# A change to a kernel

A Trainium2 kernel in Tile for eight cores. Each change is traced through the code before it is run; then its result is given, and at the end why.

## The inputs

From the reference program:

~~~python
D_MODEL = 1024
BATCH = 1
SEQ = 256
DEPTH = 1
N_META = 16
S5_GROUP = 16
S5_GROUPS = 32
S5_WIDTH = S5_GROUP * S5_GROUPS
S5_STATE = 64
DT_MIN = 0.001
DT_MAX = 0.1
HG_HEADS = 4
HG_HEAD_DIM = 128
HG_WIDTH = HG_HEADS * HG_HEAD_DIM
CHUNK = 64
N_BRANCH = 2
IN_WIDTH = S5_WIDTH + 4 * HG_WIDTH + N_BRANCH * D_MODEL
IN_SPLITS = (S5_WIDTH, S5_WIDTH + HG_WIDTH, S5_WIDTH + 2 * HG_WIDTH,
             S5_WIDTH + 3 * HG_WIDTH, S5_WIDTH + 4 * HG_WIDTH)
N_EXPERTS = 32
TOP_K = 4
D_EXPERT = D_MODEL
SWIGLU_ALPHA = 1.702
SWIGLU_LIMIT = 7.0
MOE_BLOCK = 256
EPS = 1e-6
kernel_name = "hybrid_s5_hgrn2_moe_meta"
~~~

The reference program's inputs, by name, type and shape, before any split over the cores:

~~~text
x: bfloat16 [1, 256, 1024]
meta_tokens: bfloat16 [16, 1024]
norm1_gain: bfloat16 [1, 1024]
w_in: bfloat16 [1, 1024, 4608]
s5_lambda_re: bfloat16 [1, 32, 64]
s5_lambda_im: bfloat16 [1, 32, 64]
s5_log_dt: bfloat16 [1, 32]
s5_b_re: bfloat16 [1, 32, 64, 16]
s5_b_im: bfloat16 [1, 32, 64, 16]
s5_c_re: bfloat16 [1, 32, 16, 64]
s5_c_im: bfloat16 [1, 32, 16, 64]
s5_d: bfloat16 [1, 32, 16]
s5_w_glu: bfloat16 [1, 512, 512]
hgrn_lb_logits: bfloat16 [2, 512]
hgrn_norm_gain: bfloat16 [1, 512]
w_branch_s5: bfloat16 [1, 512, 1024]
w_branch_hgrn: bfloat16 [1, 512, 1024]
w_out: bfloat16 [1, 1024, 1024]
norm2_gain: bfloat16 [1, 1024]
w_router: bfloat16 [1, 1024, 32]
b_router: bfloat16 [1, 32]
w_gate_up: bfloat16 [1, 32, 1024, 2048]
b_gate_up: bfloat16 [1, 32, 2048]
w_down: bfloat16 [1, 32, 1024, 1024]
b_down: bfloat16 [1, 32, 1024]
final_norm_gain: bfloat16 [1024]
~~~

## The kernel

This version passes the check below. Parts that the changes do not touch are left out, as marked.

~~~python
import contextlib
import math
import numpy as np
import concourse.bass as bass
from concourse.libnrt import PhysicalAddress, get_dma_mask_from_physical, logical_to_physical_core_id
from concourse import mybir
ALL = ("core_a", "core_b", "hbm")
F32 = mybir.dt.float32
BF16 = mybir.dt.bfloat16
I32 = mybir.dt.int32
U8 = mybir.dt.uint8
AF = mybir.ActivationFunctionType
OP = mybir.AluOpType
AX = mybir.AxisListType
CAP = 64
REST = 256 - CAP
RING1 = 11
RING2 = 4
T = 272
MAGIC = 12582912.0
TWO_PI = 6.2831845
SEGS = ((64, 0), (32, 512), (32, 768))
NSEG = len(SEGS)
GATHER = dict(repeat="R (q s) f -> S (R q) s f", sizes={"s": 8})
# ... lines 25 to 45 left out
def _tables():
# ... lines 47 to 56 left out
    f32 = np.concatenate(cols, 1)
    return f32, off
def kernel(tc, ins, outs):
    nc = tc.nc
# ... lines 61 to 63 left out
    V, S, G, PE, SP = nc.vector, nc.scalar, nc.gpsimd, nc.tensor, nc.sync
    def act(out, in_, func, **kw):
        return S.activation(out, in_, func, **kw)
    def tt(out, a, b, op, eng=None):
        return (eng or V).tensor_tensor(out=out, in0=a, in1=b, op=op)
    def ts(out, a, s1, s2, op0, op1=None, eng=None):
        if op1 is None:
            return (eng or V).tensor_scalar(out=out, in0=a, scalar1=s1, scalar2=None, op0=op0)
        return (eng or V).tensor_scalar(out=out, in0=a, scalar1=s1, scalar2=s2, op0=op0, op1=op1)
    def stt(out, a, s, b, op0, op1, **kw):
        return V.scalar_tensor_tensor(out=out, in0=a, scalar=s, in1=b, op0=op0, op1=op1, **kw)
    es = contextlib.ExitStack()
    with es:
# ... lines 77 to 79 left out
        def ct(shape, dt, name):
            return cp.tile(shape, dt, name=name)
        def ps(shape, name, dt=F32):
            return pp.tile(shape, dt, name=name, tag="ps")
        y1all = ct([64, 8, 256], BF16, "y1all")
        p2all = ct([128, 8, 256], BF16, "p2all")
        mall = ct([128, 8, 256], BF16, "mall")
        h1all = ct([128, 8, 256], BF16, "h1all")
        lgall = ct([128, 8, 66], F32, "lgall")
        rsall = [ct([128, 8, 2 * w], BF16, f"rsall{q}") for q, (w, _) in enumerate(SEGS)]
        h2all = [ct([128, 8 + 2 * (q == NSEG - 1), w + 2], F32, f"h2all{q}") for q, (w, _) in enumerate(SEGS)]
        vx = ct([128, 3, 128], BF16, "vx")
        exch = [vx, y1all, p2all, mall, h1all, *rsall, *h2all, lgall]
        es.enter_context(tc.manual_schedule())
        cc = es.enter_context(
            tc.collective(
                replica_groups=[list(range(8))], shared_outs=[t[:] for t in exch], sems=6 + 2 * NSEG
            )
        )
        S.preload_act_table_set("exp_and_others")
# ... lines 100 to 104 left out
        xin = ins["x"][0].rearrange("(t p) c -> t p c", p=128)
        SP.dma_start(out=xr[:, 0], in_=xin[0])
        cf = ct([128, f32np.shape[1]], F32, "cf")
        SP.dma_start(out=xr[:, 1], in_=xin[1])
        wo = ct([128, 8, 128], BF16, "wo")
        SP.dma_start(out=wo[:], in_=ins["w_out"][0].rearrange("(p s) c -> p s c", s=8))
        gq = ct([20, 128], BF16, "gq")
        S.dma_start(out=gq[16:18], in_=ins["s5_lambda_re"][0].rearrange("(j g) p -> j (g p)", j=2))
        S.dma_start(out=gq[18:20], in_=ins["s5_lambda_im"][0].rearrange("(j g) p -> j (g p)", j=2))
        xm = ct([16, 1024], BF16, "xm")
        S.dma_start(out=xm[:], in_=ins["meta_tokens"][:, :])
        S.dma_start(out=gq[0:8], in_=ins["norm1_gain"][0].rearrange("(k p) -> k p", p=128))
        S.dma_start(out=gq[8:16], in_=ins["norm2_gain"][0].rearrange("(k p) -> k p", p=128))
        ldq = ct([2, 2], BF16, "ldq")
        G.dma_start(out=ldq[:], in_=ins["s5_log_dt"][0].rearrange("(j g) -> j g", j=2))
        wglu = ct([64, 8, 64], BF16, "wglu")
        G.dma_start(out=wglu[:], in_=ins["s5_w_glu"][0].rearrange("(p s) c -> p s c", s=8))
        G.dma_start(out=cf[:], in_=t_f32[:, :])
        pid = SP.partition_id()
        pidv = V.partition_id()
        hd = (pid // 2) * 128
        own = pid * 64
        oth = hd + 64 - (pid % 2) * 64
        def swap(dst, src, sem):
            for arm in tc.SwitchCoreId([mybir.EngineType.Pool], n=128):
                peer = PhysicalAddress.from_phys(logical_to_physical_core_id(arm.logical ^ 1))
                cc.remote_dma(
                    dst, src, remote_sem=cc.sems[sem], pid=peer.pnc, routing_id=peer.rid,
                    dma_engine_mask=get_dma_mask_from_physical(arm.pa.phys, peer.phys),
                )
            cc.wait_inc(cc.sems[sem], 16, acquire=[dst])
        def C(name):
            a, b = foff[name]
            return cf[:, a:b]
        esA = contextlib.ExitStack()
        sp = esA.enter_context(tc.sbuf_pool(name="work", bufs=1))
        def wt(shape, dt, name, tag=None):
            return sp.tile(shape, dt, name=name, tag=tag or name)
        wi = wt([128, 8, 768], BF16, "wi", tag="wi")
        win = ins["w_in"][0].rearrange("(k p) c -> p k c", p=128)
        segs = [
            (0, own, 64),
            (64, 2048 + own, 64),
            (256, 1024 + hd, 128),
            (128, 512 + hd, 128),
            (640, 1536 + oth, 64),
            (704, 1536 + own, 64),
            (384, 2560 + pid * 128, 128),
            (512, 3584 + pid * 128, 128),
        ]
        br = ct([128, 2, 16], BF16, "br")
        bi = ct([128, 2, 16], BF16, "bi")
        cr_ = ct([64, 64], BF16, "cr_")
        ci_ = ct([64, 64], BF16, "ci_")
        lbq = ct([2, 128], BF16, "lbq")
        for i, (c0, src, n) in enumerate(segs):
            SP.dma_start(out=wi[:, :, c0 : c0 + n], in_=win[:, :, bass.ds(src, n)])
            if i == 2:
                SP.dma_start(out=br[:], in_=ins["s5_b_re"][0].rearrange("(j g) p h -> (g p) j h", j=2))
                SP.dma_start(out=bi[:], in_=ins["s5_b_im"][0].rearrange("(j g) p h -> (g p) j h", j=2))
            if i == 4:
                SP.dma_start(out=cr_[:], in_=ins["s5_c_re"][0].rearrange("g h p -> (g h) p"))
                SP.dma_start(out=ci_[:], in_=ins["s5_c_im"][0].rearrange("g h p -> (g h) p"))
            if i == 2:
                SP.dma_start(out=lbq[:], in_=ins["hgrn_lb_logits"][:, bass.ds(hd, 128)])
        hown = ct([128, 2, 128], BF16, "hown")
        wb = ct([128, 8, 128], BF16, "wb")
        SP.dma_start(out=wb[0:64], in_=ins["w_branch_s5"][0].rearrange("(p s) c -> p s c", s=8))
        SP.dma_start(out=wb[64:128], in_=ins["w_branch_hgrn"][0].rearrange("(p s) c -> p s c", s=8))
        wr = ct([128, 32], BF16, "wr")
        g2o = ct([128, 1], BF16, "g2o")
# ... lines 176 to 181 left out
        def late_loads():
            G.dma_start(out=wr[:], in_=ins["w_router"][0])
            G.dma_start(out=row[:, 128:160], in_=ins["b_router"][0].rearrange("(o c) -> o c", o=1))
            G.dma_start(out=bgu[:], in_=ins["b_gate_up"][0].rearrange("e (j r) -> j e r", j=8))
            o = 0
            for w, c in SEGS:
                sl = bass.ds(pidg * w + c, w)
                G.dma_start(out=bdn[:, o : o + w], in_=ins["b_down"][0][:, sl])
                G.dma_start(out=row[:, o : o + w], in_=ins["final_norm_gain"][sl].rearrange("(o c) -> o c", o=1))
                o += w
        stream, slots = [], []
        def paced(dst, src):
            d = SP.dma_start(out=dst, in_=src)
            if len(stream) >= 4:
                tc.add_manual_dep(
                    d.ins,
                    stream[-4].ins.name,
                    mybir.DependencyInfo(mybir.DependencyClass.Sync, mybir.DependencyReason.DATA),
                    reason="pace",
                )
            stream.append(d)
        def load_slot(i, pool, tag):
            e, q = divmod(i, 6)
            w = pool.tile([128, 4096], BF16, name="w", tag=tag)
# ... lines 206 to 212 left out
            elif e < 3:
                v = w[:].rearrange("p (j c) -> p j c", j=4)
                for j in range(4):
                    r = 512 * (q - 4) + 128 * j
                    paced(v[:, j, :], ins["w_down"][0, e, r : r + 128, :])
            else:
                v = w[:].rearrange("p (j c) -> p j c", j=8)
                src = ins["w_down"][0, e].rearrange("(j p) c -> p j c", p=128)
                if q == 4:
                    pieces = [(a, a + 2, 0, 512) for a in range(0, 8, 2)]
                else:
                    pieces = [(0, 4, 0, 256), (4, 8, 0, 256), (0, 4, 256, 512), (4, 6, 256, 512), (6, 8, 256, 512)]
                for a, b, c, d in pieces:
                    paced(v[:, a:b, c:d], src[:, a:b, 512 * (q - 4) + c : 512 * (q - 4) + d])
            slots.append(v)
        for i in range(RING1):
            load_slot(i, wp, "w")
        identb = ct([128, 128], BF16, "identb")
        ones = ct([128, 128], BF16, "ones")
        eps = ct([128, 1], F32, "eps")
        rmask = ct([128, T], F32, "rmask")
        warm = ct([128, 512], BF16, "warm")
        V.memset(ones[:], 1.0)
        V.memset(warm[:], 0.0)
        V.memset(eps[:], 1e-6)
        quarter = ct([128, 1], F32, "quarter")
        V.memset(quarter[:], 0.25)
        V.memset(rmask[:], 1.0)
        V.memset(rmask[:, 0:1], 0.0)
        V.memset(rmask[:, 16:272].rearrange("p (c l) -> p c l", l=32)[:, :, 0:1], 0.0)
        ssq = ct([128, 3], F32, "ssq")
        V.memset(ssq[:], 1.0)
# ... lines 245 to 251 left out
        def warm_at(tile_, n):
            w = tile_[:].rearrange("p a b -> p (a b)")
            for _ in range(n):
                PE.matmul(w, ones[:], warm[:], start=True, stop=True)
        def warm_pe(n):
            w_ps = ps([128, 512], "w_ps")
            for _ in range(n):
                PE.matmul(w_ps[:], ones[:], warm[:], start=True, stop=True)
        warm_pe(5)
        ldb = ct([2, 2, 64], BF16, "ldb")
        V.tensor_copy(out=ldb[:], in_=ldq[:].unsqueeze(2).to_broadcast([2, 2, 64]))
        gt_ps = ps([128, 22], "gt_ps", BF16)
        PE.transpose(gt_ps[:, 0:20], gq[:], identb[0:20, 0:20])
        PE.transpose(gt_ps[:, 20:22], ldb[:].rearrange("p g c -> p (g c)"), identb[0:2, 0:2])
        g12 = ct([128, 22], F32, "g12")
        warm_pe(7)
        lr, li, ldt = g12[:, 16:18], g12[:, 18:20], g12[:, 20:22]
        junk = wt([128, 1024], BF16, "junk", tag="x2b")
        junk2 = wt([128, 1024], BF16, "junk2", tag="x2a")
        s_ = {}
        def sm(name, n=2):
            s_[name] = wt([128, n], F32, "s5_" + name)
            return s_[name][:]
        dt, x_, th, e_, tx = sm("dt"), sm("x"), sm("th"), sm("e"), sm("tx")
        tu, nn, tri, trs = sm("tu"), sm("nn"), sm("tri", 6), sm("trs", 6)
# ... lines 277 to 279 left out
        act(junk[:], xr[:, 0], AF.Square, accum_out=ssq[:, 0:1])
        S.copy(out=g12[:], in_=gt_ps[:])
        act(dt, ldt, AF.Exp)
        act(junk[0:16], xm[:], AF.Square, accum_out=ssq[0:16, 2:3])
        stt(junk2[:], xr[:, 1], 1.0, xr[:, 1], OP.mult, OP.mult, accum_out=ssq[:, 1:2])
        m_, m2, rec, lrr, lii = sm("m"), sm("m2"), sm("rec"), sm("lrr"), sm("lii")
        lam_ops = [
# ... lines 287 to 310 left out
        act(tx, x_, AF.Tanh, scale=0.5)
        act(trs, tri, AF.Sin, scale=TWO_PI)
# ... lines 313 to 325 left out
        ts(em1, e_, 1.0, None, OP.add, eng=G)
        tt(em1, em1, tx, OP.mult, eng=G)
        rr = sm("rr")
        ts(rr, em1, 1.0, None, OP.add, eng=G)
        nr = sm("nr")
        tt(nr, em1, cosw, OP.mult, eng=G)
        sh2 = sm("sh2")
        tt(sh2, shw, shw, OP.mult, eng=G)
        ts(sh2, sh2, -2.0, None, OP.mult, eng=G)
        tt(nr, sh2, nr, OP.add, eng=G)
        ni = sm("ni")
        tt(ni, rr, sinw, OP.mult, eng=G)
        a1, a2, cre, cim = sm("a1"), sm("a2"), sm("cre"), sm("cim")
        a3, a4 = sm("a3"), sm("a4")
        tt(a1, nr, lrr, OP.mult, eng=G)
        tt(a2, ni, lii, OP.mult, eng=G)
        tt(a3, ni, lrr, OP.mult, eng=G)
        tt(a4, nr, lii, OP.mult, eng=G)
        tt(cre, a1, a2, OP.add, eng=G)
        tt(cim, a3, a4, OP.subtract, eng=G)
# ... lines 346 to 349 left out
        def b16(a):
            return a.unsqueeze(2).to_broadcast([128, 2, 16])
# ... lines 352 to 359 left out
        for j in range(2):
            for c, src in enumerate((bbr, bbi)):
                tt(
                    bd[:, j, c, :].rearrange("p (g h) -> p g h", g=4),
                    src[:, j, :].unsqueeze(1).to_broadcast([128, 4, 16]),
                    bm[:, j, :].unsqueeze(2).to_broadcast([128, 4, 16]),
                    OP.mult,
                    eng=G,
                )
        dsk = ct([64, 1], BF16, "dsk")
        G.dma_start(out=dsk[:], in_=ins["s5_d"][0].rearrange("g (h o) -> (g h) o", o=1))
        hgain = ct([128, 1], BF16, "hgain")
        G.dma_start(out=hgain[64:128, :], in_=ins["hgrn_norm_gain"][0].rearrange("(c o) -> c o", o=1))
        cx = wt([64, 2, 4, 64], BF16, "cx")
        for c, src in enumerate((cr_, ci_)):
            tt(
                cx[:, c],
                src[:].unsqueeze(1).to_broadcast([64, 4, 64]),
                C("cmaskC")[0:64].unsqueeze(2).to_broadcast([64, 4, 64]),
                OP.mult,
                eng=G,
            )
        asb = wt([128, 2, 128], BF16, "asb")
        G.memset(asb[:], 0.0)
        xg = wt([128, 8, T], BF16, "xg")
        tps = [ps([128, 2, T], "tp", BF16) for _ in range(4)]
        for i, (n, lo) in enumerate(((128, 16), (128, 144), (16, 0))):
            for k in range(8):
                src = xn[:, i, 128 * k : 128 * k + 128] if n == 128 else xnm[:, 128 * k : 128 * k + 128]
                PE.transpose(tps[k // 2][:, k % 2, lo : lo + n], src, identb[0:n, 0:n])
        for k in range(4):
            act(xg[:, k], tps[k // 2][:, k % 2], AF.Copy, scale=g12[:, k : k + 1])
        for k in (4, 6):
            tt(
                xg[:, k : k + 2], tps[k // 2][:],
                g12[:, k : k + 2].unsqueeze(2).to_broadcast([128, 2, T]), OP.mult,
            )
        ts(pn[:], ph[:], MAGIC, MAGIC, OP.add, OP.subtract)
        tt(ph[:], ph[:], pn[:], OP.subtract)
        def proj(c0, m, lo, name, p=None, ks=range(8)):
            p = p if p is not None else ps([m, T - lo], name)[:]
            for k in ks:
                PE.matmul(p, wi[:, k, c0 : c0 + m], xg[:, k, lo:T], start=(k == 0), stop=(k == 7))
            return p
        uo = proj(0, 128, 0, "uo")
        uT = wt([64, T], BF16, "uT")
        S.copy(out=uT[:], in_=uo[0:64, :])
        tab = wt([128, 4, T], F32, "tab")
        act(tab[:], ph[:], AF.Sin, scale=TWO_PI)
        S.preload_act_table_set("exp_and_others")
        tabb = wt([128, 4, 256], BF16, "tabb")
        lbt = ct([128, 5], F32, "lbt")
        bt_ps = ps([64, 4, 128], "bt_ps", BF16)
        for j in range(2):
            for c in range(2):
                PE.transpose(bt_ps[:, 2 * j + c, :], bd[:, j, c, :], identb[:])
        bt = wt([64, 4, 128], BF16, "bt")
        V.tensor_copy(out=bt[:], in_=bt_ps[:])
        f_ps = proj(256, 128, 0, "f_ps", ks=range(2))
        bu = []
        for i in range(4):
            b = ps([128, T], "bu")
            PE.matmul(b[:], bt[:, i, :], uT[:], start=True, stop=True)
            bu.append(b)
        lb_ps = ps([128, 1], "lb_ps")
        PE.matmul(lb_ps[:], lbq[:], pm[:], start=True, stop=True)
        act(lbt[:, 1:2], lb_ps[:], AF.Tanh, scale=0.5)
        proj(256, 128, 0, "f_ps", f_ps, range(2, 8))
        W = [wt([128, 4, T], F32, "W0", tag="bigA"), wt([128, 4, T], F32, "W1", tag="bigB")]
        for j in range(2):
            cj, sj = tab[:, 2 + j, :], tab[:, j, :]
# ... lines 431 to 434 left out
            tt(W[j][:, 3], bu[2 * j][:], sj, OP.mult)
            tt(W[j][:, 2], W[j][:, 2], W[j][:, 3], OP.subtract, eng=G)
        G.tensor_copy(out=tabb[:], in_=tab[:, :, 16:])
        thf = wt([128, T], F32, "thf")
        act(thf[:], f_ps, AF.Tanh, scale=0.5)
        tho = wt([128, 256], F32, "tho")
        act(tho[64:128], uo[64:128, 16:], AF.Tanh, scale=0.5)
        sgo = wt([128, 256], F32, "sgo")
        q_ps = proj(128, 128, 16, "q_ps")
        qT = wt([128, 256], F32, "qT")
        thq = wt([128, 256], F32, "thq")
        act(thq[:], q_ps, AF.Tanh, scale=0.5)
        ts(lbt[:, 2:3], lbt[:, 1:2], -0.25, 0.25, OP.mult, OP.add)
        ts(lbt[:, 3:4], lbt[:, 2:3], -1.0, 1.0, OP.mult, OP.add)
        ts(lbt[:, 4:5], lbt[:, 2:3], -1.0, None, OP.mult)
        fT = wt([128, T], F32, "fT")[:]
        kT = wt([128, T], F32, "kT")[:]
        ts(fT, thf[:], lbt[:, 2:3], lbt[:, 3:4], OP.mult, OP.add)
        ts(kT, thf[:], lbt[:, 4:5], lbt[:, 2:3], OP.mult, OP.add, eng=G)
        stt(sgo[64:128], tho[64:128], 1.0, uo[64:128, 16:], OP.add, OP.mult)
        stt(qT[:], thq[:], 1.0, q_ps, OP.add, OP.mult)
        zz = [wt([128, 2, T], BF16, "zz0"), wt([128, 2, T], BF16, "zz1")]
        for j in range(2):
            rb = rr[:, j : j + 1].to_broadcast([128, T])
            for c in range(2):
                V.tensor_tensor_scan(
                    out=zz[j][:, c], data0=rb, data1=W[j][:, 2 * c], initial=0.0, op0=OP.mult, op1=OP.add
                )
        v_ps = ps([128, 3, 128], "v_ps")
        for i, (n, lo) in enumerate(((128, 16), (128, 144), (16, 0))):
            for k in range(8):
                PE.matmul(
                    v_ps[0:n, i, :], xg[:, k, lo : lo + n], wi[:, k, 640:768],
                    start=(k == 0), stop=(k == 7),
                )
        vn = wt([128, 3, 128], BF16, "vn")
        S.copy(out=vn[:, 0:2], in_=v_ps[:, 0:2])
        S.copy(out=vn[0:16, 2], in_=v_ps[0:16, 2])
        swap(vx[:, 0:2].rearrange("p a b -> p (a b)"), vn[:, 0:2].rearrange("p a b -> p (a b)"), 11)
        g_ps = ps([128, 2, 256], "g_ps")
        for i in range(2):
            proj(384 + 128 * i, 128, 16, "g", g_ps[:, i, :])
        ct_ps = ps([128, 4, 64], "ct_ps", BF16)
        for c in range(2):
            for j in range(2):
# ... lines 480 to 485 left out
        nct = wt([128, 4, 64], BF16, "nct")
        S.copy(out=ctr[:], in_=ct_ps[:, 0:2, :])
        S.mul(nct[:], ct_ps[:], -1.0)
        gth = wt([128, 2, 256], F32, "gth")
        act(gth[:], g_ps[:], AF.Tanh, scale=0.5)
        hgt = wt([128, 9, T], F32, "hgt", tag="wi")
        lf, bT, e1, e2, exq, exk, exb, ro = (hgt[:, i, :] for i in range(8))
        S.preload_act_table_set("natural_log_exp_and_others")
        act(lf, fT, AF.Ln)
        late_loads()
        pr = [wt([128, 4, 256], BF16, "pr0"), wt([128, 4, 256], BF16, "pr1")]
        y_ps = ps([64, 256], "y_ps")
        n = 0
        for j in range(2):
# ... lines 500 to 504 left out
            tt(pr[j][:, 3], zi, cj, OP.mult)
            for q, w in enumerate((ctr[:, j], nct[:, j], nct[:, 2 + j], nct[:, 2 + j])):
                PE.matmul(y_ps[:], w, pr[j][:, q, :], start=(n == 0), stop=(n == 7))
                n += 1
        xo_ps = ps([128, 2, 128], "xo_ps", BF16)
        G.tensor_copy(out=hown[:], in_=xr[:, :, bass.ds(pidg * 128, 128)])
        for t in range(2):
            PE.transpose(xo_ps[:, t, :], hown[:, t, :], identb[:])
        xoT = ct([128, 256], BF16, "xoT")
        S.copy(out=xoT[:].rearrange("p (t c) -> p t c", t=2), in_=xo_ps[:])
        wrf = ct([128, 32], F32, "wrf")
        V.tensor_copy(out=g2o[:], in_=g12[:, bass.ds(pidv + 8, 1)])
        tt(wrf[:], wr[:], g2o[:].to_broadcast([128, 32]), OP.mult)
        usb = ct([128, 128], BF16, "usb")
        ts(usb[:], tcol[:, 0:128], pcol[:], None, OP.is_gt)
        am = ct([128, 4, 32], U8, "am")
        stt(
            am[:], tcol[:, 0:128].rearrange("p (c l) -> p c l", c=4), pcol[:],
            C("cmask").unsqueeze(2).to_broadcast([128, 4, 32]), OP.is_ge, OP.mult,
        )
        bone = ct([8, 8, CAP], BF16, "bone")
        V.tensor_copy(out=bone[:], in_=identb[0:8, 0:8].unsqueeze(2).to_broadcast([8, 8, CAP]))
        warm_pe(16)
        vb = wt([128, 2, 4, 128], BF16, "vb", tag="x4")
        for t in range(2):
            tt(
                vb[:, t],
                vn[:, t, :].unsqueeze(1).to_broadcast([128, 4, 128]),
                C("cmask").unsqueeze(2).to_broadcast([128, 4, 128]),
                OP.mult,
                eng=G,
            )
        V.tensor_tensor_scan(out=bT, data0=rmask[:], data1=lf, initial=0.0, op0=OP.mult, op1=OP.add)
        b3 = bT[:, 16:].rearrange("p (c l) -> p c l", l=32)
        e13 = e1[:, 0:256].rearrange("p (c l) -> p c l", l=32)
        tt(e13, b3, b3[:, :, 15:16].to_broadcast([128, 8, 32]), OP.subtract)
        ts(e1[:, 0:256], e1[:, 0:256], 80.0, -80.0, OP.min, OP.max)
        tt(
            e2[:, 16:].rearrange("p (c l) -> p c l", l=32),
            b3[:, :, 31:32].to_broadcast([128, 8, 32]), b3, OP.subtract, eng=G,
        )
        tt(e2[:, 0:16], bT[:, 15:16].to_broadcast([128, 16]), bT[:, 0:16], OP.subtract, eng=G)
        act(exq[:, 0:256], e1[:, 0:256], AF.Exp)
        act(exk[:, 0:256], e1[:, 0:256], AF.Exp, scale=-1.0)
        yf = wt([64, 256], F32, "yf")
        yc = wt([64, 256], F32, "yc")
        y3 = wt([64, 256], F32, "y3")
        stt(yf[:], uT[:, 16:], dsk[:], y_ps[:], OP.mult, OP.add)
        ts(yc[:], yf[:], -7.4, None, OP.max)
        tt(y3[:], yc[:], yc[:], OP.mult)
        ts(y3[:], y3[:], 0.044715, 1.0, OP.mult, OP.add)
        tt(y3[:], y3[:], yc[:], OP.mult)
        act(y3[:], y3[:], AF.Exp, scale=-2.0 * math.sqrt(2.0 / math.pi))
        act(y3[:], y3[:], AF.Ln, bias=1.0)
        act(y3[:], y3[:], AF.Exp, scale=-1.0)
        act(e2, e2, AF.Exp)
        act(exb[:, 0:256], bT[:, 16:], AF.Exp)
        qd = wt([128, 256], BF16, "qd")
        kd = wt([128, 256], BF16, "kd")
        qi = wt([128, 256], BF16, "qi")
        ko = wt([128, T], BF16, "ko")
        tt(qd[:], qT[:], exq[:, 0:256], OP.mult)
        tt(kd[:], kT[:, 16:], exk[:, 0:256], OP.mult)
        p1 = wt([64, 256], BF16, "p1")
        tt(p1[:], yf[:], y3[:], OP.mult)
        tt(ko[:], kT, e2, OP.mult)
        cc.remote_dma_broadcast_einops(y1all[:], p1[:], remote_sem=cc.sems[0], **GATHER)
        cc.wait_inc(cc.sems[0], 16, acquire=[y1all[:]])
        tt(qi[:], qT[:], exb[:, 0:256], OP.mult, eng=G)
        a_ps = ps([128, 2, 128], "a_ps")
        for t in range(2):
            sl = slice(128 * t, 128 * t + 128)
            PE.matmul(a_ps[:, t], kd[:, sl], qd[:, sl], start=True, stop=True)
        kot_ps = ps([128, 3, 128], "kot_ps", BF16)
        PE.transpose(kot_ps[:, 0, :], ko[:, 16:144], identb[:])
        PE.transpose(kot_ps[:, 1, :], ko[:, 144:272], identb[:])
        PE.transpose(kot_ps[0:16, 2, :], ko[:, 0:16], identb[:])
        kot = wt([128, 3, 128], BF16, "kot")
        S.copy(out=kot[0:16, 2, :], in_=kot_ps[0:16, 2, :])
        S.copy(out=kot[:, 0:2, :], in_=kot_ps[:, 0:2, :])
        for t in range(2):
            V.copy_predicated(out=asb[:, t, :], mask=am[:].rearrange("p c l -> p (c l)"), data=a_ps[:, t])
        kvm = ps([128, 128], "kvm")
        PE.matmul(kvm[:], kot[0:16, 2, :], vn[0:16, 2, :], start=True, stop=True)
        kvs = []
        for t in range(2):
            kv = ps([128, 4, 128], "kv")
            PE.matmul(
                kv[:].rearrange("p c e -> p (c e)"), kot[:, t, :],
                vb[:, t].rearrange("p c e -> p (c e)"), start=True, stop=True,
            )
            kvs.append(kv)
        st = wt([128, 8, 128], F32, "st", tag="bigA")
        sb = wt([128, 8, 128], BF16, "sb", tag="x2b")
        V.tensor_copy(out=st[:, 0], in_=kvm[:])
        exb3 = exb[:, 0:256].rearrange("p (c l) -> p c l", l=32)
        o_ps = ps([128, 256], "o_ps")
        for t in range(2):
            PE.matmul(
                o_ps[:, 128 * t : 128 * t + 128], vn[:, t, :], asb[:, t, :],
                start=(t == 0), stop=False, skip_group_check=True,
            )
        z_ps = ps([64, 256], "z_ps")
        zc = wt([64, 256], F32, "zc")
        def step(c):
            stt(st[:, c + 1], st[:, c], exb3[:, c, 31:32], kvs[c // 4][:, c % 4], OP.mult, OP.add)
        def inter(c):
            S.copy(out=sb[:, c], in_=st[:, c] if c else kvm[:])
            PE.matmul(
                o_ps[:, 32 * c : 32 * c + 32], sb[:, c], qi[:, 32 * c : 32 * c + 32],
                start=False, stop=(c == 7), skip_group_check=True,
            )
        for c in range(5):
            step(c)
            warm_pe(1)
            inter(c)
        for r in range(8):
            PE.matmul(z_ps[:], wglu[:, r, :], y1all[:, r, :], start=(r == 0), stop=(r == 7))
        for c in range(5, 8):
            if c < 7:
                step(c)
            inter(c)
        osq = wt([128, 256], BF16, "osq")
        act(osq[:], o_ps[:], AF.Square)
        os_ps = ps([128, 256], "os_ps")
        PE.matmul(os_ps[:], ones[:], osq[:], start=True, stop=True)
        p2 = wt([128, 256], BF16, "p2")
        ts(zc[:], z_ps[:], -43.0, None, OP.max)
        act(zc[:], zc[:], AF.Exp, scale=-1.0)
        act(zc[:], zc[:], AF.Ln, bias=1.0)
        act(zc[:], zc[:], AF.Exp, scale=-1.0)
        act(ro[64:128, 0:256], os_ps[64:128], AF.Ln, scale=0.25 / 128, bias=eps[64:128])
        act(ro[64:128, 0:256], ro[64:128, 0:256], AF.Exp, scale=-0.5)
        tt(p2[0:64], zc[:], p1[:], OP.mult)
        hg4 = ct([128, 1], F32, "hg4")
        ts(hg4[64:128], hgain[64:128], 0.25, None, OP.mult)
        tt(sgo[64:128], sgo[64:128], o_ps[64:128], OP.mult)
        stt(p2[64:128], sgo[64:128], hg4[64:128], ro[64:128, 0:256], OP.mult, OP.mult)
        for h in (slice(0, 64), slice(64, 128)):
            cc.remote_dma_broadcast_einops(p2all[h], p2[h], remote_sem=cc.sems[1], **GATHER)
        cc.wait_inc(cc.sems[1], 32, acquire=[p2all[:]])
        warm_pe(12)
        bs_ps = ps([128, 256], "bs_ps")
# ... lines 648 to 656 left out
        cc.remote_dma_broadcast_einops(mall[:], mg[:], remote_sem=cc.sems[2], **GATHER)
        cc.wait_inc(cc.sems[2], 16, acquire=[mall[:]])
        esA.close()
        sp = es.enter_context(tc.sbuf_pool(name="work2", bufs=1, reuse_waits="tile"))
# ... lines 661 to 686 left out
        V.tensor_copy(out=lgm[:], in_=lg_ps[:].rearrange("p t c -> p (t c)"))
# ... lines 688 to 693 left out
        cc.remote_dma_broadcast_einops(h1all[:], h1o[:], remote_sem=cc.sems[3], repeat="R p f -> S p R f")
        cc.wait_inc(cc.sems[4], 16, acquire=[lgall[:]])
        cc.wait_inc(cc.sems[3], 16, acquire=[h1all[:]])
        bg_ps = ps([128, 3, 2, 8], "bg_ps", BF16)
        for e in range(3):
# ... lines 699 to 704 left out
        V.tensor_copy(out=bgT[:], in_=bg_ps[:])
        row_ps = ps([128, 160], "row_ps")
        PE.matmul(row_ps[:], ones[0:1, :], row[:], start=True, stop=True)
        V.tensor_copy(out=gfbr[:], in_=row_ps[:])
# ... lines 709 to 731 left out
        V.tensor_copy(out=mskl[:], in_=msk[:, :, own4])
        V.tensor_copy(out=mskb[:], in_=mskl[:])
# ... lines 734 to 772 left out
        V.tensor_reduce(out=mxf[:], in_=ct_ps2[:], axis=AX.X, op=OP.max)
        V.tensor_copy(out=mxi[:], in_=mxf[:])
# ... lines 775 to 780 left out
        V.reciprocal(out=rden[:], in_=den[:])
        wtb = wt([128, 2, 32], BF16, "wtb")
        tt(wts[:], wts[:], rden[:].unsqueeze(2).to_broadcast([128, 2, 32]), OP.mult)
        V.tensor_copy(out=wtb[:], in_=wts[:])
# ... lines 785 to 817 left out
        def bias_terms():
            bt_ps2 = ps([128, 2, 128], "bt_ps2")
            for t in range(2):
                PE.matmul(bt_ps2[:, t, :], wlT[:, t, :], bdn[:], start=True, stop=True)
            for q, (w, _) in enumerate(SEGS):
                o = (0, 64, 96)[q]
                V.tensor_copy(out=h1s[q][:, 1], in_=bt_ps2[:, :, o : o + w])
        def gate_up(e, middle):
# ... lines 826 to 839 left out
            ga = sp.tile([128, 8, CAP], F32, name="ga")
            up = sp.tile([128, 8, CAP], F32, name="up")
            th_ = sp.tile([128, 8, CAP], F32, name="th_")
            hd_ = sp.tile([128, 8, CAP], BF16, name="hd_", bufs=2)
# ... lines 844 to 854 left out
        def gate_up_last(middle):
# ... lines 856 to 878 left out
            ga = sp.tile([128, 8, CAP], F32, name="ga")
            up = sp.tile([128, 8, CAP], F32, name="up")
            th_ = sp.tile([128, 8, CAP], F32, name="th_")
            hd_ = sp.tile([128, 8, CAP], BF16, name="hd_", bufs=2)
# ... lines 883 to 900 left out
            def flat(tile_, n):
                return tile_[:].rearrange("p a b c -> p (a b c)")[:, 0:n]
# ... lines 903 to 978 left out
        class Down:
            def __init__(self, e, hd_):
                self.e, self.hd, self.tmp = e, hd_, tmps[-1]
            def mm(self):
                yT = self.yT = ps([128, 8, CAP], "yT")
                for j in range(8):
                    w = slots[6 * self.e + 4 + j // 4][:, j % 4, :]
                    for m in range(8):
                        PE.matmul(
                            yT[:, m, :], w[:, 128 * m : 128 * m + 128], self.hd[:, j, :],
                            start=(j == 0 and m == 0), stop=(j == 7), skip_group_check=True,
                        )
                self.ys = sp.tile([128, 8, CAP], BF16, name="ys")
                V.tensor_copy(out=self.ys[:, 0:4], in_=yT[:, 0:4])
                S.copy(out=self.ys[:, 4:8], in_=yT[:, 4:8])
            def tr(self):
                lo = CAP * (self.e % 2)
                ty = self.ty = ps([128, 8, 128], "ty", BF16)
                for m in range(8):
                    PE.transpose(ty[lo : lo + CAP, m, :], self.ys[:, m, :], identb[:])
                yv = yes[self.e // 2][lo : lo + CAP].rearrange("p (m c) -> p m c", m=8)
                V.tensor_copy(out=yv[:, 0:4], in_=ty[lo : lo + CAP, 0:4])
                S.copy(out=yv[:, 4:8], in_=ty[lo : lo + CAP, 4:8])
        def acc(q, t):
            return accs[(q, t)][:]
        def combine(pair, ye, q, first, last):
            w, c = SEGS[q]
            for t in range(2):
                if first:
                    accs[(q, t)] = ps([128, 8 * w], "acc")
                PE.matmul(
                    acc(q, t), cw[:, pair, t, :], ye[:, c : c + 8 * w],
                    start=first, stop=last, skip_group_check=True,
                )
# ... lines 1013 to 1026 left out
            def weights(q, js):
                for j in js:
                    for m in range(ms[q]):
                        PE.matmul(
                            yT[q][:, m, :], slots[22 + q][:, j, 128 * m : 128 * m + 128], hd_[:, j, :],
                            start=(j == 0 and m == 0), stop=(j == 7), skip_group_check=True,
                        )
            def turn(q):
                for m in range(ms[q]):
                    PE.transpose(ty[q][CAP:128, m, :], ys[q][:, m, :], identb[:])
                o = 512 * q
                yv = ye[CAP:128, o : o + 128 * ms[q]].rearrange("p (m c) -> p m c", m=ms[q])
                S.copy(out=yv, in_=ty[q][CAP:128, 0 : ms[q]])
            def tokens(js):
                for j in js:
                    PE.matmul(
                        yc[CAP:128, :], hd_[:, j, :], slots[23][:, j, 256:512], start=(j == 0), stop=(j == 7)
                    )
# ... lines 1045 to 1059 left out
        def send_part(q):
            w, _ = SEGS[q]
            part = wt([128, 8, 2, w], BF16, f"part{q}", tag=("ga", "th_", "up")[q])
            for t in range(2):
                src = acc(q, t).rearrange("p (s c) -> p s c", s=8)
                (V.tensor_copy if t == (q < 2) else S.copy)(out=part[:, :, t, :], in_=src)
            cc.remote_dma_broadcast_einops(
                rsall[q][:], part[:].rearrange("p s t c -> p s (t c)"),
                remote_sem=cc.sems[5 + q], rearrange="R p S f -> S p R f",
            )
        D = [Down(0, gate_up(0, {}))]
# ... lines 1071 to 1085 left out
        def red(q, t):
            return r_ps[q][:, t, :] if q == 1 else r_ps[q][t][:]
        def partials(q):
            w = SEGS[q][0]
            cc.wait_inc(cc.sems[5 + q], 16, acquire=[rsall[q][:]])
            terms = [h1s[q][:, i].rearrange("p t c -> p (t c)") for i in range(2)]
            terms += [rsall[q][:, c, :] for c in range(8)]
# ... lines 1093 to 1124 left out
        for q, (w, _) in enumerate(SEGS):
            cc.wait_inc(cc.sems[5 + NSEG + q], 16, acquire=[h2all[q][:, 0:8]])
            w2 = SEGS[2][0]
            dst = h2all[2][:, 8 + q, w2 : w2 + 2] if q < 2 else ss3[:]
# ... lines 1129 to 1147 left out
~~~

## The check

Each version is built for the chip and then run in the instruction-level simulator with its race detector on. The run must end, and the outputs must be finite and agree with the reference within bounds. A version can fail by a data race, a semaphore race, a deadlock, NaN or inf, wrong values, a read of memory that it has not written, or a refusal by the build. The simulator fills memory that was never written with NaN and refuses most reads of bytes that still belong to an earlier tile. Tile gives a tile its slot at its first write; tiles of one tag take their slots in the order in which the code first writes them, while other ready work may be reordered; a deadlock over slots is found when the kernel is built.

## Change 1, to the kernel above

~~~diff
--- before.py
+++ after.py
@@ -88,12 +88,13 @@
         lgall = ct([128, 8, 66], F32, "lgall")
         rsall = [ct([128, 8, 2 * w], BF16, f"rsall{q}") for q, (w, _) in enumerate(SEGS)]
         h2all = [ct([128, 8 + 2 * (q == NSEG - 1), w + 2], F32, f"h2all{q}") for q, (w, _) in enumerate(SEGS)]
-        vx = ct([128, 3, 128], BF16, "vx")
-        exch = [vx, y1all, p2all, mall, h1all, *rsall, *h2all, lgall]
+        vn = ct([128, 2, 192], BF16, "vn")
+        hx = ct([128, 1056], BF16, "hx")
+        exch = [vn, hx, y1all, p2all, mall, h1all, *rsall, *h2all, lgall]
         es.enter_context(tc.manual_schedule())
         cc = es.enter_context(
             tc.collective(
-                replica_groups=[list(range(8))], shared_outs=[t[:] for t in exch], sems=6 + 2 * NSEG
+                replica_groups=[list(range(8))], shared_outs=[t[:] for t in exch], sems=7 + 2 * NSEG
             )
         )
         S.preload_act_table_set("exp_and_others")
@@ -122,9 +123,7 @@
         G.dma_start(out=cf[:], in_=t_f32[:, :])
         pid = SP.partition_id()
         pidv = V.partition_id()
-        hd = (pid // 2) * 128
         own = pid * 64
-        oth = hd + 64 - (pid % 2) * 64
         def swap(dst, src, sem):
             for arm in tc.SwitchCoreId([mybir.EngineType.Pool], n=128):
                 peer = PhysicalAddress.from_phys(logical_to_physical_core_id(arm.logical ^ 1))
@@ -140,25 +139,28 @@
         sp = esA.enter_context(tc.sbuf_pool(name="work", bufs=1))
         def wt(shape, dt, name, tag=None):
             return sp.tile(shape, dt, name=name, tag=tag or name)
-        wi = wt([128, 8, 768], BF16, "wi", tag="wi")
+        wi_ = wt([128, 8 * 576], BF16, "wi", tag="wi")
+        def wiv(c, n):
+            return wi_[:, 8 * c : 8 * c + 8 * n].rearrange("p (k c) -> p k c", k=8)
         win = ins["w_in"][0].rearrange("(k p) c -> p k c", p=128)
+        uo_w, fq_w, v_w = wiv(0, 128), wiv(128, 128), wiv(256, 64)
+        g_w = [wiv(320, 128), wiv(448, 128)]
         segs = [
-            (0, own, 64),
-            (64, 2048 + own, 64),
-            (256, 1024 + hd, 128),
-            (128, 512 + hd, 128),
-            (640, 1536 + oth, 64),
-            (704, 1536 + own, 64),
-            (384, 2560 + pid * 128, 128),
-            (512, 3584 + pid * 128, 128),
+            (uo_w[:, :, 0:64], own),
+            (uo_w[:, :, 64:128], 2048 + own),
+            (fq_w[:, :, 0:64], 1024 + own),
+            (fq_w[:, :, 64:128], 512 + own),
+            (v_w, 1536 + own),
+            (g_w[0], 2560 + pid * 128),
+            (g_w[1], 3584 + pid * 128),
         ]
         br = ct([128, 2, 16], BF16, "br")
         bi = ct([128, 2, 16], BF16, "bi")
         cr_ = ct([64, 64], BF16, "cr_")
         ci_ = ct([64, 64], BF16, "ci_")
-        lbq = ct([2, 128], BF16, "lbq")
-        for i, (c0, src, n) in enumerate(segs):
-            SP.dma_start(out=wi[:, :, c0 : c0 + n], in_=win[:, :, bass.ds(src, n)])
+        lbq = ct([2, 64], BF16, "lbq")
+        for i, (dst, src) in enumerate(segs):
+            SP.dma_start(out=dst, in_=win[:, :, bass.ds(src, dst.shape[2])])
             if i == 2:
                 SP.dma_start(out=br[:], in_=ins["s5_b_re"][0].rearrange("(j g) p h -> (g p) j h", j=2))
                 SP.dma_start(out=bi[:], in_=ins["s5_b_im"][0].rearrange("(j g) p h -> (g p) j h", j=2))
@@ -166,7 +168,7 @@
                 SP.dma_start(out=cr_[:], in_=ins["s5_c_re"][0].rearrange("g h p -> (g h) p"))
                 SP.dma_start(out=ci_[:], in_=ins["s5_c_im"][0].rearrange("g h p -> (g h) p"))
             if i == 2:
-                SP.dma_start(out=lbq[:], in_=ins["hgrn_lb_logits"][:, bass.ds(hd, 128)])
+                SP.dma_start(out=lbq[:], in_=ins["hgrn_lb_logits"][:, bass.ds(own, 64)])
         hown = ct([128, 2, 128], BF16, "hown")
         wb = ct([128, 8, 128], BF16, "wb")
         SP.dma_start(out=wb[0:64], in_=ins["w_branch_s5"][0].rearrange("(p s) c -> p s c", s=8))
@@ -231,10 +233,10 @@
         ones = ct([128, 128], BF16, "ones")
         eps = ct([128, 1], F32, "eps")
         rmask = ct([128, T], F32, "rmask")
-        warm = ct([128, 512], BF16, "warm")
+        warm = rmask[:, 0:256].bitcast(BF16)
         V.memset(ones[:], 1.0)
-        V.memset(warm[:], 0.0)
         V.memset(eps[:], 1e-6)
+        V.memset(vn[:, 1, 128:192], 0.0)
         quarter = ct([128, 1], F32, "quarter")
         V.memset(quarter[:], 0.25)
         V.memset(rmask[:], 1.0)
@@ -252,11 +254,11 @@
         def warm_at(tile_, n):
             w = tile_[:].rearrange("p a b -> p (a b)")
             for _ in range(n):
-                PE.matmul(w, ones[:], warm[:], start=True, stop=True)
+                PE.matmul(w, ones[:], warm, start=True, stop=True)
         def warm_pe(n):
             w_ps = ps([128, 512], "w_ps")
             for _ in range(n):
-                PE.matmul(w_ps[:], ones[:], warm[:], start=True, stop=True)
+                PE.matmul(w_ps[:], ones[:], warm, start=True, stop=True)
         warm_pe(5)
         ldb = ct([2, 2, 64], BF16, "ldb")
         V.tensor_copy(out=ldb[:], in_=ldq[:].unsqueeze(2).to_broadcast([2, 2, 64]))
@@ -396,35 +398,35 @@
             )
         ts(pn[:], ph[:], MAGIC, MAGIC, OP.add, OP.subtract)
         tt(ph[:], ph[:], pn[:], OP.subtract)
-        def proj(c0, m, lo, name, p=None, ks=range(8)):
-            p = p if p is not None else ps([m, T - lo], name)[:]
+        def proj(w, lo, name, p=None, ks=range(8)):
+            p = p if p is not None else ps([w.shape[2], T - lo], name)[:]
             for k in ks:
-                PE.matmul(p, wi[:, k, c0 : c0 + m], xg[:, k, lo:T], start=(k == 0), stop=(k == 7))
+                PE.matmul(p, w[:, k, :], xg[:, k, lo:T], start=(k == 0), stop=(k == 7))
             return p
-        uo = proj(0, 128, 0, "uo")
+        uo = proj(uo_w, 0, "uo")
         uT = wt([64, T], BF16, "uT")
         S.copy(out=uT[:], in_=uo[0:64, :])
         tab = wt([128, 4, T], F32, "tab")
         act(tab[:], ph[:], AF.Sin, scale=TWO_PI)
         S.preload_act_table_set("exp_and_others")
         tabb = wt([128, 4, 256], BF16, "tabb")
-        lbt = ct([128, 5], F32, "lbt")
+        lbt = ct([64, 5], F32, "lbt")
         bt_ps = ps([64, 4, 128], "bt_ps", BF16)
         for j in range(2):
             for c in range(2):
                 PE.transpose(bt_ps[:, 2 * j + c, :], bd[:, j, c, :], identb[:])
         bt = wt([64, 4, 128], BF16, "bt")
         V.tensor_copy(out=bt[:], in_=bt_ps[:])
-        f_ps = proj(256, 128, 0, "f_ps", ks=range(2))
+        fq = proj(fq_w, 0, "fq", ks=range(2))
         bu = []
         for i in range(4):
             b = ps([128, T], "bu")
             PE.matmul(b[:], bt[:, i, :], uT[:], start=True, stop=True)
             bu.append(b)
-        lb_ps = ps([128, 1], "lb_ps")
+        lb_ps = ps([64, 1], "lb_ps")
         PE.matmul(lb_ps[:], lbq[:], pm[:], start=True, stop=True)
         act(lbt[:, 1:2], lb_ps[:], AF.Tanh, scale=0.5)
-        proj(256, 128, 0, "f_ps", f_ps, range(2, 8))
+        proj(fq_w, 0, "fq", fq, range(2, 8))
         W = [wt([128, 4, T], F32, "W0", tag="bigA"), wt([128, 4, T], F32, "W1", tag="bigB")]
         for j in range(2):
             cj, sj = tab[:, 2 + j, :], tab[:, j, :]
@@ -435,24 +437,24 @@
             tt(W[j][:, 3], bu[2 * j][:], sj, OP.mult)
             tt(W[j][:, 2], W[j][:, 2], W[j][:, 3], OP.subtract, eng=G)
         G.tensor_copy(out=tabb[:], in_=tab[:, :, 16:])
-        thf = wt([128, T], F32, "thf")
-        act(thf[:], f_ps, AF.Tanh, scale=0.5)
+        thf = wt([64, T], F32, "thf")
+        act(thf[:], fq[0:64], AF.Tanh, scale=0.5)
+        thq = wt([64, 256], F32, "thq")
+        qT = wt([64, 256], F32, "qT")
+        act(thq[:], fq[64:128, 16:], AF.Tanh, scale=0.5)
+        S.copy(out=qT[:], in_=fq[64:128, 16:])
         tho = wt([128, 256], F32, "tho")
         act(tho[64:128], uo[64:128, 16:], AF.Tanh, scale=0.5)
         sgo = wt([128, 256], F32, "sgo")
-        q_ps = proj(128, 128, 16, "q_ps")
-        qT = wt([128, 256], F32, "qT")
-        thq = wt([128, 256], F32, "thq")
-        act(thq[:], q_ps, AF.Tanh, scale=0.5)
         ts(lbt[:, 2:3], lbt[:, 1:2], -0.25, 0.25, OP.mult, OP.add)
         ts(lbt[:, 3:4], lbt[:, 2:3], -1.0, 1.0, OP.mult, OP.add)
         ts(lbt[:, 4:5], lbt[:, 2:3], -1.0, None, OP.mult)
-        fT = wt([128, T], F32, "fT")[:]
-        kT = wt([128, T], F32, "kT")[:]
+        fT = wt([64, T], F32, "fT")[:]
+        kT = wt([64, T], F32, "kT")[:]
         ts(fT, thf[:], lbt[:, 2:3], lbt[:, 3:4], OP.mult, OP.add)
         ts(kT, thf[:], lbt[:, 4:5], lbt[:, 2:3], OP.mult, OP.add, eng=G)
         stt(sgo[64:128], tho[64:128], 1.0, uo[64:128, 16:], OP.add, OP.mult)
-        stt(qT[:], thq[:], 1.0, q_ps, OP.add, OP.mult)
+        stt(qT[:], thq[:], 1.0, qT[:], OP.add, OP.mult)
         zz = [wt([128, 2, T], BF16, "zz0"), wt([128, 2, T], BF16, "zz1")]
         for j in range(2):
             rb = rr[:, j : j + 1].to_broadcast([128, T])
@@ -460,20 +462,19 @@
                 V.tensor_tensor_scan(
                     out=zz[j][:, c], data0=rb, data1=W[j][:, 2 * c], initial=0.0, op0=OP.mult, op1=OP.add
                 )
-        v_ps = ps([128, 3, 128], "v_ps")
+        v_ps = ps([128, 3, 64], "v_ps")
         for i, (n, lo) in enumerate(((128, 16), (128, 144), (16, 0))):
             for k in range(8):
                 PE.matmul(
-                    v_ps[0:n, i, :], xg[:, k, lo : lo + n], wi[:, k, 640:768],
+                    v_ps[0:n, i, :], xg[:, k, lo : lo + n], v_w[:, k, :],
                     start=(k == 0), stop=(k == 7),
                 )
-        vn = wt([128, 3, 128], BF16, "vn")
-        S.copy(out=vn[:, 0:2], in_=v_ps[:, 0:2])
-        S.copy(out=vn[0:16, 2], in_=v_ps[0:16, 2])
-        swap(vx[:, 0:2].rearrange("p a b -> p (a b)"), vn[:, 0:2].rearrange("p a b -> p (a b)"), 11)
+        S.copy(out=vn[:, 1, 0:128].rearrange("p (t c) -> p t c", t=2), in_=v_ps[:, 0:2])
+        S.copy(out=vn[0:16, 1, 128:192], in_=v_ps[0:16, 2])
+        swap(vn[:, 0], vn[:, 1], 5 + 2 * NSEG)
         g_ps = ps([128, 2, 256], "g_ps")
         for i in range(2):
-            proj(384 + 128 * i, 128, 16, "g", g_ps[:, i, :])
+            proj(g_w[i], 16, "g", g_ps[:, i, :])
         ct_ps = ps([128, 4, 64], "ct_ps", BF16)
         for c in range(2):
             for j in range(2):
@@ -489,7 +490,8 @@
         gth = wt([128, 2, 256], F32, "gth")
         act(gth[:], g_ps[:], AF.Tanh, scale=0.5)
         hgt = wt([128, 9, T], F32, "hgt", tag="wi")
-        lf, bT, e1, e2, exq, exk, exb, ro = (hgt[:, i, :] for i in range(8))
+        lf, bT, e1, e2, exq, exk, exb = (hgt[0:64, i, :] for i in range(7))
+        ro = hgt[:, 7, :]
         S.preload_act_table_set("natural_log_exp_and_others")
         act(lf, fT, AF.Ln)
         late_loads()
@@ -512,6 +514,45 @@
             PE.transpose(xo_ps[:, t, :], hown[:, t, :], identb[:])
         xoT = ct([128, 256], BF16, "xoT")
         S.copy(out=xoT[:].rearrange("p (t c) -> p t c", t=2), in_=xo_ps[:])
+        warm_pe(16)
+        qd, kd, qi, ko = (hx[:, o : o + n] for o, n in ((0, 256), (256, 256), (512, 256), (768, T)))
+        exd = hx[:, 1040:1056].bitcast(F32)
+        yf = wt([64, 256], F32, "yf")
+        yc = wt([64, 256], F32, "yc")
+        y3 = wt([64, 256], F32, "y3")
+        stt(yf[:], uT[:, 16:], dsk[:], y_ps[:], OP.mult, OP.add)
+        ts(yc[:], yf[:], -7.4, None, OP.max)
+        V.tensor_tensor_scan(out=bT, data0=rmask[0:64], data1=lf, initial=0.0, op0=OP.mult, op1=OP.add)
+        b3 = bT[:, 16:].rearrange("p (c l) -> p c l", l=32)
+        e13 = e1[:, 0:256].rearrange("p (c l) -> p c l", l=32)
+        tt(e13, b3, b3[:, :, 15:16].to_broadcast([64, 8, 32]), OP.subtract)
+        ts(e1[:, 0:256], e1[:, 0:256], 80.0, -80.0, OP.min, OP.max)
+        tt(
+            e2[:, 16:].rearrange("p (c l) -> p c l", l=32),
+            b3[:, :, 31:32].to_broadcast([64, 8, 32]), b3, OP.subtract, eng=G,
+        )
+        tt(e2[:, 0:16], bT[:, 15:16].to_broadcast([64, 16]), bT[:, 0:16], OP.subtract, eng=G)
+        act(exb[:, 0:256], bT[:, 16:], AF.Exp)
+        act(exq[:, 0:256], e1[:, 0:256], AF.Exp)
+        act(exk[:, 0:256], e1[:, 0:256], AF.Exp, scale=-1.0)
+        act(e2, e2, AF.Exp)
+        tt(y3[:], yc[:], yc[:], OP.mult)
+        ts(y3[:], y3[:], 0.044715, 1.0, OP.mult, OP.add)
+        exb3 = exb[:, 0:256].rearrange("p (c l) -> p c l", l=32)
+        V.tensor_copy(out=exd[0:64].unsqueeze(2), in_=exb3[:, :, 31:32])
+        tt(qi[0:64], qT[:], exb[:, 0:256], OP.mult)
+        tt(qd[0:64], qT[:], exq[:, 0:256], OP.mult)
+        tt(kd[0:64], kT[:, 16:], exk[:, 0:256], OP.mult)
+        tt(ko[0:64], kT, e2, OP.mult)
+        swap(hx[64:128], hx[0:64], 6 + 2 * NSEG)
+        tt(y3[:], y3[:], yc[:], OP.mult)
+        act(y3[:], y3[:], AF.Exp, scale=-2.0 * math.sqrt(2.0 / math.pi))
+        act(y3[:], y3[:], AF.Ln, bias=1.0)
+        act(y3[:], y3[:], AF.Exp, scale=-1.0)
+        p1 = wt([64, 256], BF16, "p1")
+        tt(p1[:], yf[:], y3[:], OP.mult)
+        cc.remote_dma_broadcast_einops(y1all[:], p1[:], remote_sem=cc.sems[0], **GATHER)
+        cc.wait_inc(cc.sems[0], 16, acquire=[y1all[:]])
         wrf = ct([128, 32], F32, "wrf")
         V.tensor_copy(out=g2o[:], in_=g12[:, bass.ds(pidv + 8, 1)])
         tt(wrf[:], wr[:], g2o[:].to_broadcast([128, 32]), OP.mult)
@@ -524,53 +565,16 @@
         )
         bone = ct([8, 8, CAP], BF16, "bone")
         V.tensor_copy(out=bone[:], in_=identb[0:8, 0:8].unsqueeze(2).to_broadcast([8, 8, CAP]))
-        warm_pe(16)
         vb = wt([128, 2, 4, 128], BF16, "vb", tag="x4")
         for t in range(2):
-            tt(
-                vb[:, t],
-                vn[:, t, :].unsqueeze(1).to_broadcast([128, 4, 128]),
-                C("cmask").unsqueeze(2).to_broadcast([128, 4, 128]),
-                OP.mult,
-                eng=G,
-            )
-        V.tensor_tensor_scan(out=bT, data0=rmask[:], data1=lf, initial=0.0, op0=OP.mult, op1=OP.add)
-        b3 = bT[:, 16:].rearrange("p (c l) -> p c l", l=32)
-        e13 = e1[:, 0:256].rearrange("p (c l) -> p c l", l=32)
-        tt(e13, b3, b3[:, :, 15:16].to_broadcast([128, 8, 32]), OP.subtract)
-        ts(e1[:, 0:256], e1[:, 0:256], 80.0, -80.0, OP.min, OP.max)
-        tt(
-            e2[:, 16:].rearrange("p (c l) -> p c l", l=32),
-            b3[:, :, 31:32].to_broadcast([128, 8, 32]), b3, OP.subtract, eng=G,
-        )
-        tt(e2[:, 0:16], bT[:, 15:16].to_broadcast([128, 16]), bT[:, 0:16], OP.subtract, eng=G)
-        act(exq[:, 0:256], e1[:, 0:256], AF.Exp)
-        act(exk[:, 0:256], e1[:, 0:256], AF.Exp, scale=-1.0)
-        yf = wt([64, 256], F32, "yf")
-        yc = wt([64, 256], F32, "yc")
-        y3 = wt([64, 256], F32, "y3")
-        stt(yf[:], uT[:, 16:], dsk[:], y_ps[:], OP.mult, OP.add)
-        ts(yc[:], yf[:], -7.4, None, OP.max)
-        tt(y3[:], yc[:], yc[:], OP.mult)
-        ts(y3[:], y3[:], 0.044715, 1.0, OP.mult, OP.add)
-        tt(y3[:], y3[:], yc[:], OP.mult)
-        act(y3[:], y3[:], AF.Exp, scale=-2.0 * math.sqrt(2.0 / math.pi))
-        act(y3[:], y3[:], AF.Ln, bias=1.0)
-        act(y3[:], y3[:], AF.Exp, scale=-1.0)
-        act(e2, e2, AF.Exp)
-        act(exb[:, 0:256], bT[:, 16:], AF.Exp)
-        qd = wt([128, 256], BF16, "qd")
-        kd = wt([128, 256], BF16, "kd")
-        qi = wt([128, 256], BF16, "qi")
-        ko = wt([128, T], BF16, "ko")
-        tt(qd[:], qT[:], exq[:, 0:256], OP.mult)
-        tt(kd[:], kT[:, 16:], exk[:, 0:256], OP.mult)
-        p1 = wt([64, 256], BF16, "p1")
-        tt(p1[:], yf[:], y3[:], OP.mult)
-        tt(ko[:], kT, e2, OP.mult)
-        cc.remote_dma_broadcast_einops(y1all[:], p1[:], remote_sem=cc.sems[0], **GATHER)
-        cc.wait_inc(cc.sems[0], 16, acquire=[y1all[:]])
-        tt(qi[:], qT[:], exb[:, 0:256], OP.mult, eng=G)
+            for h in range(2):
+                tt(
+                    vb[:, t, :, 64 * h : 64 * h + 64],
+                    vn[:, h, 64 * t : 64 * t + 64].unsqueeze(1).to_broadcast([128, 4, 64]),
+                    C("cmask").unsqueeze(2).to_broadcast([128, 4, 64]),
+                    OP.mult,
+                    eng=G,
+                )
         a_ps = ps([128, 2, 128], "a_ps")
         for t in range(2):
             sl = slice(128 * t, 128 * t + 128)
@@ -585,7 +589,7 @@
         for t in range(2):
             V.copy_predicated(out=asb[:, t, :], mask=am[:].rearrange("p c l -> p (c l)"), data=a_ps[:, t])
         kvm = ps([128, 128], "kvm")
-        PE.matmul(kvm[:], kot[0:16, 2, :], vn[0:16, 2, :], start=True, stop=True)
+        PE.matmul(kvm[:], kot[0:16, 2, :], vn[0:16, :, 128:192], start=True, stop=True)
         kvs = []
         for t in range(2):
             kv = ps([128, 4, 128], "kv")
@@ -597,17 +601,18 @@
         st = wt([128, 8, 128], F32, "st", tag="bigA")
         sb = wt([128, 8, 128], BF16, "sb", tag="x2b")
         V.tensor_copy(out=st[:, 0], in_=kvm[:])
-        exb3 = exb[:, 0:256].rearrange("p (c l) -> p c l", l=32)
         o_ps = ps([128, 256], "o_ps")
         for t in range(2):
-            PE.matmul(
-                o_ps[:, 128 * t : 128 * t + 128], vn[:, t, :], asb[:, t, :],
-                start=(t == 0), stop=False, skip_group_check=True,
-            )
+            for h in range(2):
+                PE.matmul(
+                    o_ps[64 * h : 64 * h + 64, 128 * t : 128 * t + 128],
+                    vn[:, h, 64 * t : 64 * t + 64], asb[:, t, :],
+                    start=(t == 0), stop=False, skip_group_check=True,
+                )
         z_ps = ps([64, 256], "z_ps")
         zc = wt([64, 256], F32, "zc")
         def step(c):
-            stt(st[:, c + 1], st[:, c], exb3[:, c, 31:32], kvs[c // 4][:, c % 4], OP.mult, OP.add)
+            stt(st[:, c + 1], st[:, c], exd[:, c : c + 1], kvs[c // 4][:, c % 4], OP.mult, OP.add)
         def inter(c):
             S.copy(out=sb[:, c], in_=st[:, c] if c else kvm[:])
             PE.matmul(
~~~

### Trace

1. The diff, hunk by hunk.
 - `vx` goes. `vn` [128,2,192] and `hx` [128,1056] become constant, shared tiles, and `sems` goes from 12 to 13.
 - `hd` and `oth` go. `wi` becomes flat [128,4608] with block views, and `segs` has seven loads.
 - `lbq` is [2,64]. `warm` becomes a bf16 view of `rmask`, and a memset of `vn[:, 1, 128:192]` is added.
 - `proj` takes a weight view, `fq` replaces `f_ps` and `q_ps`, and `lbt`, `thf`, `thq`, `qT`, `fT`, `kT` have 64 rows.
 - `v_ps` is [128,3,64]. Two swaps use semaphores 11 and 12.
 - The decay block works on 64 rows, writes `hx[0:64]` and moves up. `vb`, `kvm`, `o_ps` and `step` read the new layouts.

2. Semaphores. `NSEG` is 3. Printed uses are 0 to 4, `5 + q` = 5..7, `5 + NSEG + q` = 8..10, then `5 + 2 * NSEG` = 11 and `6 + 2 * NSEG` = 12. Thirteen semaphores cover 0..12. Each of 11 and 12 has one sender, the core `arm.logical ^ 1`, and one wait for 16. No two increments can satisfy one wait.

3. Weight blocks. `wiv(c, n)` covers columns 8c to 8c+8n: 0..1024, 1024..2048, 2048..2560, 2560..3584, 3584..4608, and 8*576 = 4608. The blocks tile the buffer without gap or overlap. `uo_w` and `fq_w` each get two loads of 64 columns, so every byte has a writer. For core 3, `own` = 192. The old head base was 128 and the old own half was 128+64 = 192, so the f, q and v columns 1216, 704 and 1728 are the second half of that head. For core 2, 128 is the first half. The pair therefore covers the head.

4. Does `hgt`, sharing tag "wi", overwrite weights still needed? Its first write is `act(lf, fT, AF.Ln)`, after the last reader `proj(g_w[i], 16, "g", ...)` in code order, and Tile's release waits on all readers. The slot is the larger of 9216 and 9*272*4 = 9792 bytes.

5. `warm = rmask[:, 0:256].bitcast(BF16)` gives 512 bf16 columns. The three memsets of `rmask` come before `warm_pe(5)`, so PE waits for them. The float 1.0 splits into bf16 0 and 1, which is finite. `warm_pe` results are never read in the printed code. Whether a hidden line calls `warm_at`, or wants zeros from `warm`, is not shown.

6. `fq`. PE writes 128 rows: f in 0:64, q in 64:128. Start is at k=0 and stop at k=7, with the `bu` and `lb_ps` matmuls in other banks between, since each "ps" tile has its own bank. `S.copy(out=qT[:], in_=fq[64:128, 16:])` reads PSUM at partition 64 and writes SBUF at 0, both quadrant starts. `stt(qT[:], thq[:], 1.0, qT[:], ...)` then has both SBUF inputs at partition 0. Its output equals its input exactly, in unit order. One PSUM allocation fewer (`q_ps`) relaxes the ring.

7. `vn`. Memset covers `[:, 1, 128:192]`, then `S.copy` fills `[:, 1, 0:128]` and rows 0:16 of the meta block, so all 192 columns of the source are written before the swap reads it. The peer writes `vn[:, 0]`, which has no earlier local access. `acquire=[dst]` orders its readers. The old order was other half, then own half; `h=0` peer and `h=1` own keep it, and so `o_ps[64:128]` still meets the own `sgo[64:128]`.

8. `hx`. Offsets 0, 256, 512, 768 with widths 256, 256, 256, 272 end at 1040; `exd` takes 1040:1056, 8 floats at byte 2080, a multiple of 4. All of `hx[0:64]` is written by five V instructions before `swap(hx[64:128], hx[0:64], ...)`. Is the peer's arrival in rows 64:128 racing a local access? No local line writes those rows, and the readers (`a_ps`, `kot_ps`, `step`, `inter`) follow the acquire. The rows hold own keys first on both cores; q, k, ko and `exd` share that order, so the contraction over rows is unaffected.

9. Could the swaps deadlock? Each core issues its send before its wait, and the data it sends needs only local work: `e2` on G, exponentials on ACT, products on V. None needs the peer's `hx` data. The `y1all` gather follows in the same order on every core. `vb` moved on G behind that gather, but `p1` does not depend on `vb`, so there is no cycle.

10. Accumulation in `o_ps`. With t=0, h=0 start clears the bits of the bank in quadrants 0 and 1; h=1 clears quadrants 2 and 3. With t=1, start=False lands in columns 128:256 whose bits are clear and overwrites. `inter(0)`..`inter(7)` then add over 128 rows with all bits set. The Trainium skill's PSUM page gives the clearing as bank by written quadrants, so the second start does not clear the first half. M=64 at partitions 0 and 64 are column tiles, not row tiles, which may share the bank.

11. `kvm`. The moving operand `vn[0:16, :, 128:192]` is 16 by (2,64), 128 elements, and the output has 128 columns. Counts agree; the output is flat while the operand has two free dims. The hardware takes step/count pairs per operand, so this is legal there; whether the builder compares ranks is not shown.

12. `step(c)` reads `exd[:, c : c + 1]`, fp32 [128,1], for c=0, 4 and 6: columns within 0..7, each the chunk's last position `exb3[:, :, 31:32]`. The remote copy carries raw bytes as bf16, and nothing in between converts them. `exb3` is no longer read later. `ro = hgt[:, 7, :]` keeps 128 rows for its use at 64:128.

13. Moved names. `dsk`, `uT`, `y_ps` all have writers above their new place. `usb` and `am` still precede `copy_predicated`. `qd` through `ko` are defined from `hx` before use. `bT` scans `rmask[0:64]` and `lf` of 64 rows, matching.

14. Space. Constant tiles: `hx` +2112, `warm` -1024, `lbq` -128, `vn` against `vx` equal, so +960 bytes. "work" shrinks by 2496 for tag "wi" alone, plus 768 and 2080 for the removed tiles. Whether "work2" sits near the limit cannot be formed from the printed lines.

15. Weighing. No printed line gives a race, an unwritten read or a wrong index. The riskiest new access is the peer's write of `hx[64:128]` against the PE reads, closed by `cc.wait_inc(cc.sems[sem], 16, acquire=[dst])`. The remaining doubts are build checks: the rank of the `kvm` operand, and 960 bytes under "work2". The forecast is a pass.

Verdict before the run: it passes the check (chance of passing: 75 in 100).

### Result

The version produced NaN or inf.

~~~text
concourse.bass_interp.WorkerFailure: Worker process crashed during simulation: 5 (exit code 1), 6 (exit code 1), 8 (exit code 1)
Worker 5 raised bass_rust.NonfiniteError: hx_115 has 2 nan elements, 0.002959280303030303%
(The other workers' errors are in this exception's `raised`, and on stderr.)
~~~

## Trying a fix

The message names `hx` with 2 NaN elements, 0.0029593 percent, so the access has 67584 = 64 * 1056 elements: the shape of `hx[0:64]`, the source of `swap(hx[64:128], hx[0:64], 6 + 2 * NSEG)`. Workers 6 and 8 also crashed; their errors are not shown. The change packs fp32 decays through `exd = hx[:, 1040:1056].bitcast(F32)` but sends the row as BF16. The low half of an fp32 is arbitrary mantissa bits; as bf16, about 1 pattern in 256 has an all-ones exponent. There are 64 * 8 = 512 such halves, so about two are expected. A repair must send words that stay finite. Making `hx` F32 does: a pair of bf16 takes its exponent from the finite upper element. The swap's operands then stay plain. The other reinterpretation, `warm`, only yields 0 and 1.

~~~diff
--- before.py
+++ after.py
@@ -90,5 +90,5 @@
         h2all = [ct([128, 8 + 2 * (q == NSEG - 1), w + 2], F32, f"h2all{q}") for q, (w, _) in enumerate(SEGS)]
         vn = ct([128, 2, 192], BF16, "vn")
-        hx = ct([128, 1056], BF16, "hx")
+        hx = ct([128, 528], F32, "hx")
         exch = [vn, hx, y1all, p2all, mall, h1all, *rsall, *h2all, lgall]
         es.enter_context(tc.manual_schedule())
@@ -516,6 +516,8 @@
         S.copy(out=xoT[:].rearrange("p (t c) -> p t c", t=2), in_=xo_ps[:])
         warm_pe(16)
-        qd, kd, qi, ko = (hx[:, o : o + n] for o, n in ((0, 256), (256, 256), (512, 256), (768, T)))
-        exd = hx[:, 1040:1056].bitcast(F32)
+        qd, kd, qi, ko = (
+            hx[:, o : o + n].bitcast(BF16) for o, n in ((0, 128), (128, 128), (256, 128), (384, T // 2))
+        )
+        exd = hx[:, 520:528]
         yf = wt([64, 256], F32, "yf")
         yc = wt([64, 256], F32, "yc")
~~~

Each transferred fp32 word is now either a decay or two finite bf16 values, so none reads as NaN. The views end at word 384 + 136 = 520, `exd` fills 520:528, and the tile keeps 2112 bytes per partition. Matmuls and transposes now take bitcast slices, as `warm` already does. The remaining risk is a second fault behind the swap, in the values or order of the reworked recurrence; the trace showed none. Chance of passing: 80 in 100.

The patched version passed the check.

The run confirms that the bf16 reading of the packed decays was what the simulator rejected; it was not run on a chip. The patch only quiets the check: the products, the decays and the bytes sent are the same as before. It gives up nothing of the change, and no other printed place needs mending. "A repair must send words that stay finite" goes further than the run, which tried no integer view.

## Why change 1 failed

The rule, that values are tested under the type of the operand that reads them, is inferred from the element count in the message and from the passing repair. Before the change no decay crossed cores: `step` read `exb3` directly as fp32, and the swap carried only bf16 values in a bf16 tile.

On a chip only the checker objects: the Trainium skill's DMA page defines a cast as differing source and destination dtypes, and here both are BF16, so the bytes are copied. Not run there.

The trace in hindsight. Step 12 reached the place and closed it on the wrong test: "The remote copy carries raw bytes as bf16, and nothing in between converts them." That settles the values after the copy, but not what a checker that rejects NaN on the way sees in the bf16 view. Step 8 had the offsets, 8 floats at byte 2080, and asked about coverage, a race and the order of the rows, not about how the values read as bf16. Splitting a typical float, as step 5 did for 1.0 in `warm`, would have shown it: 1.0 has a zero low half, but a decay from `AF.Exp` has arbitrary low bits. Step 15 is therefore wrong that only build checks remained in doubt.

Step 9 is also loose: "Each core issues its send before its wait" treats `cc.wait_inc` as an executed wait. It is not executed itself here but makes later accesses of the acquired buffer wait; the absence of a cycle still holds.

To carry over. When fp32 values are packed by `bitcast` into a BF16 tile that is then moved as BF16, check the low halves as bf16 numbers against a NaN-checking simulator; declaring the tile F32 with finite bf16 views inside avoids the false NaN.
